# A change to a kernel

A Trainium2 kernel in raw Bass. Each change is traced through the code before it is run; then its result is given, and at the end why.

## The inputs

From the reference program:

~~~python
D_MODEL = 1024
BATCH = 1
SEQ = 1024
DEPTH = 1
DEC_BATCH = 8
DEC_SEQ = 4
PAST_LEN = 8192
PAGE_SIZE = 128
S5_WIDTH = D_MODEL // 4
S5_GROUP = 16
S5_GROUPS = S5_WIDTH // S5_GROUP
S5_STATE = 64
S5_DT_MIN = 1e-3
S5_DT_MAX = 1e-1
RW_WIDTH = D_MODEL // 2
RW_HEAD = 64
RW_HEADS = RW_WIDTH // RW_HEAD
RW_DECAY_LORA = 32
RW_AAA_LORA = 32
RW_GATE_LORA = 64
RW_COLS = 3 * RW_WIDTH + RW_DECAY_LORA + RW_AAA_LORA + RW_GATE_LORA
RW_SPLITS = (RW_WIDTH, 2 * RW_WIDTH, 3 * RW_WIDTH, 3 * RW_WIDTH + RW_DECAY_LORA,
             3 * RW_WIDTH + RW_DECAY_LORA + RW_AAA_LORA)
RW_GN_EPS = 1e-5 * RW_HEAD
HG_WIDTH = D_MODEL // 4
HG_HEAD = 64
HG_HEADS = HG_WIDTH // HG_HEAD
HG_CHUNK = 16
HG_GATE_FLOOR = 1e-30
N_BRANCH = 3
IN_COLS = S5_WIDTH + RW_COLS + 4 * HG_WIDTH + N_BRANCH * D_MODEL
D_FF = 256 * ((8 * D_MODEL // 3 + 255) // 256)
CONV_W = 3
RMS_EPS = 1e-6
F32 = jnp.float32
kernel_name = 'hybrid_s5_rwkv7_hgrn2_convffn_step'
~~~

The reference program's inputs, by name, type and shape:

~~~text
x_prompt: float32 [1, 1024, 1024]
x_sample: float32 [8, 4, 1024]
c_prompt: float32 [1, 1024]
c_sample: float32 [8, 1024]
state_s5: float32 [1, 8, 16, 64, 2]
state_rwkv_shift: float32 [1, 8, 1664]
state_rwkv: float32 [1, 8, 8, 64, 64]
state_hgrn: float32 [1, 8, 4, 64, 64]
state_ffn_conv: float32 [1, 8, 2, 5632]
w_ada: float32 [1, 1024, 6144]
b_ada: float32 [1, 6144]
g_mix: float32 [1, 1024]
g_ffn: float32 [1, 1024]
w_in: float32 [1, 1024, 6016]
s5_lambda_re: float32 [1, 16, 64]
s5_lambda_im: float32 [1, 16, 64]
s5_log_dt: float32 [1, 16]
s5_b_re: float32 [1, 16, 64, 16]
s5_b_im: float32 [1, 16, 64, 16]
s5_c_re: float32 [1, 16, 16, 64]
s5_c_im: float32 [1, 16, 16, 64]
s5_d: float32 [1, 256]
s5_w_glu: float32 [1, 256, 256]
s5_b_glu: float32 [1, 256]
rw_mu: float32 [1, 1664]
rw_w0: float32 [1, 512]
rw_w2: float32 [1, 32, 512]
rw_a0: float32 [1, 512]
rw_a2: float32 [1, 32, 512]
rw_g2: float32 [1, 64, 512]
rw_k_k: float32 [1, 512]
rw_k_a: float32 [1, 512]
rw_r_k: float32 [1, 8, 64]
rw_ln_w: float32 [1, 512]
rw_ln_b: float32 [1, 512]
hg_lb: float32 [1, 256]
hg_norm: float32 [1, 256]
w_lift_a: float32 [1, 256, 1024]
w_lift_b: float32 [1, 512, 1024]
w_lift_c: float32 [1, 256, 1024]
w_out: float32 [1, 1024, 1024]
w_up: float32 [1, 1024, 5632]
conv_w: float32 [1, 3, 5632]
conv_b: float32 [1, 5632]
w_down: float32 [1, 2816, 1024]
final_g: float32 [1024]
~~~

## The kernel

This version passes the check below. Parts that the changes do not touch are left out, as marked.

~~~python
import math
from contextlib import ExitStack
import concourse.bass as bass
from concourse import mybir
F32 = mybir.dt.float32
BF16 = mybir.dt.bfloat16
ALU = mybir.AluOpType
ACT = mybir.ActivationFunctionType
MUL, ADD, SUB, MAX = ALU.mult, ALU.add, ALU.subtract, ALU.max
P = 128
D = 1024
KT = D // P
TP = 1024
NS, LS = 8, 4
TS = NS * LS
T = TP + TS
# ... lines 17 to 26 left out
FF = 2816
FT = FF // P
# ... lines 29 to 32 left out
LEVELS = 6
# ... lines 34 to 40 left out
HT = T // 2
HG = HT // 2
# ... lines 43 to 50 left out
HALVES = ((0, 10), (10, 22))
# ... lines 52 to 62 left out
def two_level(n):
    return 2 * n not in (HALVES[0][0], HALVES[1][0])
def weight_chunks():
# ... lines 66 to 74 left out
    for m0, m1 in HALVES:
        out += [("up", m, PRODUCTS * len(SUBBED) + len(FLAT_AT) if two_level(m // 2) else 2 * PRODUCTS)
                for m in range(m0, m1, 2)]
        out += [("down", (m0, c), PRODUCTS) for c in range(4)]
    return out
def trunk(nc, I, O):
# ... lines 81 to 83 left out
    with ctx:
# ... lines 85 to 94 left out
        mixer = sb("mixer", [P, 1820])
        mixer_at = [0]
        def mix_sb(*shape):
            n = math.prod(shape)
            a = mixer[:, mixer_at[0]:mixer_at[0] + n]
# ... lines 100 to 126 left out
        def sem(name):
            if name not in sems:
                sems[name] = ctx.enter_context(nc.semaphore(name))
            return sems[name]
# ... lines 131 to 219 left out
        UL = 2 + T + 6 * NS
        Uab = [Yf[:, UL * i:UL * (i + 1)] for i in range(4)]
        Cb = Yf[:, 4 * UL:4 * UL + T]
# ... lines 223 to 225 left out
        BT2, BT3, BT1 = carve(0, 4, HT), carve(2112, 4, HT), carve(4224, 4, HT)
        B11, B12, B21, B22 = (hT[:, 4 * a:4 * a + 4, HT * b:HT * (b + 1)] for a in range(2) for b in range(2))
# ... lines 228 to 244 left out
        def wsrc(kind, c):
# ... lines 246 to 272 left out
            m1 = dict(HALVES)[m0]
            return [(0, m1 - m0, 256, w_down[P * m0:P * m1, 256 * q:256 * (q + 1)])]
# ... lines 275 to 333 left out
            return slice(RCH * n, RCH * (n + 1))
        rs9 = hT[:, 0, 0:XQ]
        def in_two(x):
            return x.rearrange("p (g t) -> p g t", g=2)
        M11, M12, M21, M22 = (MG[:, 4 * a:4 * a + 4, HT * b:HT * (b + 1)] for a in range(2) for b in range(2))
        hflat = hT[:, :, :].rearrange("p a b -> p (a b)")
        MT2, MT3, MT1 = (four(hflat[:, 2112 * i:2112 * (i + 1)]) for i in range(3))
        MT4 = M12
        SM = [S124[0], [four(hflat[:, 6336 + 512 * i:6848 + 512 * i]) for i in range(3)]]
        part = [Yf[:, HT * i:HT * (i + 1)] for i in range(3)]
        def out_blocks(r):
            w = wslot(index[("out", r // 2)], 0, 8, 512)
            return [w[:, 4 * b:4 * b + 4, P * (2 * (r % 2) + a):P * (2 * (r % 2) + a + 1)]
                    for a in range(2) for b in range(2)]
        def out_product(r, x):
            return signals[index[("out", r // 2)]] + PRODUCTS * (r % 2) + x
        def blocks(r):
            w = wslot(index[("up", 2 * (r // 2))], 2048 * (r % 2), 8, 256)
            return [w[:, 4 * b:4 * b + 4, P * a:P * (a + 1)] for a in range(2) for b in range(2)]
        def product(r, x):
            return signals[index[("up", 2 * (r // 2))]] + PRODUCTS * (r % 2) + x
        def sub_product(n, x, q):
            return signals[index[("up", 2 * n)]] + SUB_AT[x] + SUB_ORDER.index(q) + 1
        def flat_product(r, x):
            return signals[index[("up", 2 * (r // 2))]] + FLAT_AT[r % 2, x] + 1
        def nth(n):
            return sum(two_level(i) for i in range(n))
        def w_sum(n, k):
            behind = not two_level(n - 1)
            late = (k > 4) + (k > 8) + (k > 15) if behind else 3
            return W_SUMS * nth(n) + (9 if n < HALVES[1][0] // 2 else 15) + late + k
        def inputs_back():
            return W_SUMS * nth(HALVES[1][0] // 2) + 15
        def first_tap(r, a):
            return 4 * (r - (1 if r < HALVES[0][1] else 3)) + 2 * a
        def u_at(r, a):
            return 5 * (r // 2) + 2 + 2 * (r % 2) + a
        def taps(r, a):
            s, p = r % 2, 2 * (r // 2) + a
            u = Uab[2 * s + a]
            f = FFh[:, p - (0 if p < HALVES[0][1] else HALVES[1][0]), :]
            return u, (Cb if s else f), f, FT * s + p
        def states_bank(n):
            return 0 if two_level(n) else 6
        def rows_bank(n):
            return 1 if n + 1 < FT // 2 and two_level(n + 1) else 7
        def sums_before(r):
            return 16 + 4 * sum(not two_level(q // 2) for q in range(r))
        quarter = lambda x: x.rearrange("p (k c) -> p k c", k=2)
        piece = [carve(24220 + HT * i, HT) for i in range(7)] + [resets_f[:, 0:HT], mixer[:, 0:HT]]
        t_sums = {x: [quarter(piece[3 * i + q]) for q in range(3)] for i, x in enumerate(SUBBED)}
        lower = {6: carve(22112, HT), 7: mixer[:, HT:2 * HT], 4: mixer[:, 2 * HT:3 * HT]}
        cst = carve(27916, 64)
        def sub_sums(kk):
            at = 6336 + 1024 * (kk % 2)
            return [quarter(carve(at + 256 * i, 256)) for i in range(4)]
        def sub_weights(n, x):
            if x == 4:
                pair_ = [blocks(2 * n + i)[3] for i in range(2)]
            elif x == 6:
                pair_ = [S124[i][1] for i in range(2)]
            else:
                pair_ = [blocks(2 * n + i)[2] for i in range(2)]
            x11, x12, x21, x22 = (p_[:, k:k + 2, :] for p_ in pair_ for k in (0, 2))
            s1, s2, s4, s3 = sub_sums(3 * nth(n) + SUBBED.index(x))
            return x11, x12, x21, x22, s1, s2, (s3 if x == 6 else x21), s4
        def sub_inputs(x):
            b = {6: BT2, 7: BT3, 4: BT4}[x]
            return b[:, 0:2, 0:HG], b[:, 0:2, HG:HT], b[:, 2:4, 0:HG], b[:, 2:4, HG:HT]
        def homes(n, x):
            e, o = Uab[0], Uab[1]
            up_ = {6: e[:, 2 + HT:2 + T], 7: o[:, 2:2 + HT], 4: e[:, 2:2 + HT]}[x]
            return up_[:, 0:HG], up_[:, HG:HT], lower[x][:, 0:HG], lower[x][:, HG:HT]
        def slots(r):
            return [2 * ((x - r) % 3) for x in range(3)]
        def out_slots(r):
            return slots(r) if r else [6, 2, 4]
        def corner(r, a, b):
            u = Uab[2 * (r % 2) + a]
            return in_two(u[:, 2 + HT * b:2 + HT * (b + 1)])
# ... lines 414 to 419 left out
        tiles = lambda x: x.rearrange("p (k c) -> p k c", c=HT)
        def down_in(half, a, b, k0, k1):
            K = down_k(half)
            return FFh[:, K * a + k0:K * a + k1, HT * b:HT * (b + 1)]
        def down_k(half):
            m0, m1 = HALVES[half]
            return (m1 - m0) // 2
        def down_t1(half, k0, k1):
            if k1 <= 4:
                return tiles((carve(21056, 4 * HT), carve(6336, 4 * HT))[half])[:, k0:k1, :]
            assert k0 >= 4
            return tiles(Yf[:, 7392 + (0 if half else HT):8448])[:, k0 - 4:k1 - 4, :]
# ... lines 432 to 435 left out
        def down_part(half):
            home = (Yf[:, 6064:6064 + 3 * HT], hflat[:, 6336:6336 + 3 * HT])[half]
            return [home[:, HT * i:HT * (i + 1)] for i in range(3)]
        def down_blocks(half, c):
            K = down_k(half)
            w = wslot(index[("down", (HALVES[half][0], c))], 0, 2 * K, 256)
            return [w[:, K * b:K * b + K, P * a:P * (a + 1)] for a in range(2) for b in range(2)]
        def down_s(half, c):
            i, K = index[("down", (HALVES[half][0], c))], down_k(half)
# ... lines 445 to 452 left out
        DOWN_SUMS = 22
        T1_MADE, T2_EARLY, T2_MADE, T3_MADE, T4_MADE = 6, 7, 8, 9, 10
        def down_sum(half, c, n):
            return DOWN_SUMS * half + n + (0 if c == 0 else 10 + 4 * (c - 1))
        def down_product(half, c, n):
            return signals[index[("down", (HALVES[half][0], c))]] + n
        def down_ev(half, c, n):
            return 28 + 7 * (4 * half + c) + n
        def p12_of(r, n):
            return 4 + sum(1 if two_level(q // 2) else 2 for q in range(r)) + n + (4 if r >= HALVES[0][1] else 0)
        def p1_moved(half, c):
            return p12_of(HALVES[half][1], 0) + c + 1 - (0 if half else 4)
        block = ctx.enter_context(nc.Block())
        @block.sync
        def _(sp):
# ... lines 468 to 566 left out
            for i in range(index[("out", 1)], len(chunks)):
                k, c, _ = chunks[i]
                weights(i)
                if k == "down" and c == (0, 0):
                    sp.wait_ge(sem("x_moved"), 16 * KT)
                    sp.wait_ge(sem("gemm_done"), sub_product(HALVES[0][1] // 2 - 1, 4, SUB_ORDER[-1]))
# ... lines 573 to 577 left out
                elif k == "up" and c == HALVES[1][0]:
                    x_back(6)
                    x_back(7)
                elif k == "down" and c[0] and c[1] == 1:
                    for m in range(KT):
                        sp.wait_ge(sem(f"x_put{m % 2}"), 64)
                        if m == 6:
                            sp.wait_ge(sem("ff_ready"), FT)
# ... lines 586 to 604 left out
        def _(pool):
            done = {"step": 0}
            def step(ins):
                done["step"] += 1
                ins.then_inc(sem("pool_step"), 1)
                pool.wait_ge(sem("pool_step"), done["step"])
# ... lines 611 to 703 left out
            def d_step(half, out, a, b, op):
                done["d"] = done.get("d", 0) + 1
                pool.tensor_tensor(out, a, b, op).then_inc(sem("dn_sums"), 1)
                pool.wait_ge(sem("dn_sums"), DOWN_SUMS * half + done["d"] - 6 * half)
# ... lines 708 to 729 left out
            for n in range(FT // 2):
# ... lines 731 to 736 left out
                E, O_ = 2 * n, 2 * n + 1
                i = index[("up", E)]
                AE, AO = blocks(E), blocks(O_)
                if not two_level(n - 1):
                    pool.wait_ge(sem(f"w_in{i % 2}"), loads[i])
                    w_step(AE[2], AE[0], AE[2], SUB)
                    w_step(AO[2], AO[0], AO[2], SUB)
                    pool.wait_ge(sem("s_sums"), sums_before(E))
                    pool.wait_ge(sem("gemm_done"), product(E - 1, 2))
                    w_step(S124[0][1], AE[3], AE[2], SUB)
                    w_step(S124[1][1], AO[3], AO[2], SUB)
                    if n > 1:
                        for q in range(2):
                            pool.wait_ge(sem(f"x_put{q}"), 64)
                    fourth_input(6, E - 1, 2)
                    sub_set(n, 6)
                    fourth_input(7, E - 1, 4)
                    sub_set(n, 7)
                    w_step(S124[0][0], S124[0][1], AE[0], ADD)
                    w_step(S124[0][2], AE[1], S124[0][1], SUB)
                    pool.wait_ge(sem("gemm_done"), product(E - 1, 5))
                    w_step(S124[1][0], S124[1][1], AO[0], ADD)
                    fourth_input(4, E - 1, 6)
                    pool.wait_ge(sem("gemm_done"), product(E - 1, 7))
                    w_step(S124[1][2], AO[1], S124[1][1], SUB)
                pool.wait_ge(sem("gemm_done"), sub_product(n, 6, SUB_ORDER[-1]))
                sub_set(n, 4)
                if E + 2 in (HALVES[0][1], HALVES[1][1]):
                    half = (HALVES[0][1], HALVES[1][1]).index(E + 2)
                    K, i = down_k(half), index[("down", (HALVES[half][0], 0))]
                    pool.wait_ge(sem(f"w_in{i % 2}"), loads[i])
                    pool.wait_ge(sem("gemm_done"), flat_product(E, 3))
                    S1, S2, S4 = down_s(half, 0)
                    D11, D12, D21, D22 = down_blocks(half, 0)
                    d_step(half, S1, D21, D22, ADD)
# ... lines 772 to 778 stand in the diff
                    for k0, k1 in ((0, 4), (4, K)):
                        d_step(half, down_t1(half, k0, k1), down_in(half, 0, 1, k0, k1), down_in(half, 0, 0, k0, k1), SUB)
                    continue
                i = index[("up", E + 2)]
                AE, AO = blocks(E + 2), blocks(E + 3)
                pool.wait_ge(sem(f"w_in{i % 2}"), loads[i])
                pool.wait_ge(sem("gemm_done"), sub_product(n, 7, SUB_ORDER[-1]))
                w_step(AE[2], AE[0], AE[2], SUB)
                w_step(AO[2], AO[0], AO[2], SUB)
                w_step(S124[0][1], AE[3], AE[2], SUB)
                w_step(S124[1][1], AO[3], AO[2], SUB)
                sub_set(n + 1, 6)
                pool.wait_ge(sem("gemm_done"), sub_product(n, 4, SUB_ORDER[-1]))
                sub_set(n + 1, 7)
                w_step(S124[0][0], S124[0][1], AE[0], ADD)
                pool.wait_ge(sem("gemm_done"), flat_product(E, 3))
                w_step(S124[0][2], AE[1], S124[0][1], SUB)
                pool.wait_ge(sem("gemm_done"), flat_product(O_, 5))
                w_step(S124[1][0], S124[1][1], AO[0], ADD)
                pool.wait_ge(sem("gemm_done"), flat_product(O_, 3))
                w_step(S124[1][2], AO[1], S124[1][1], SUB)
        @block.tensor
        def _(pe):
            readers = {}
            last_read = {}
            def take(*banks):
                for b in banks:
                    if b in last_read:
                        pe.wait_ge(sem(last_read[b][0]), last_read[b][1])
            def give(name, *banks):
                readers[name] = readers.get(name, 0) + 1
# ... lines 810 to 828 left out
            def gates_part(c, n, k0, k1, b=None):
                b = 6 + n % 2 if b is None else b
# ... lines 831 to 1134 left out
            for j in range(4):
# ... lines 1136 to 1273 left out
                last = LEVELS - 1
# ... lines 1275 to 1284 left out
                for l in range(1, last):
# ... lines 1286 to 1292 left out
                zt(last, 0)
                zt(last, 1)
# ... lines 1295 to 1297 left out
                for s in range(2):
                    pe.wait_ge(sem("zt_ev"), level_at(j, last, s))
# ... lines 1300 to 1497 left out
            def multiply(b, A, B, first=True, last=True):
                for g in range(2):
                    for k in range(4):
                        m = mm(pb[b + g][:, 0:HG], A[:, k, :], B[:, k, HG * g:HG * (g + 1)], first and k == 0, last and k == 3)
                m.then_inc(sem("gemm_done"), 1)
            one2, acc2 = sq2[:, 0, :], sq2[:, 1, :]
            def squared(src, half, first=False, last=False):
                for g in range(2 * half, 2 * half + 2):
                    m = mm(pb[4 + g][:, 0:HG], ones[:], src[:, HG * g:HG * (g + 1)], first, last)
                if last:
# ... lines 1508 to 1548 left out
            squared(rstd2, 0, last=True)
# ... lines 1550 to 1552 left out
            squared(one2, 1, last=True)
# ... lines 1554 to 1563 left out
            def first_pair():
# ... lines 1565 to 1590 left out
                pe.wait_ge(sem("comb"), 2)
                pe.wait_ge(sem("h_ready"), 10)
                multiply(w, A22, BT4)
                for b, at in ((z, 1), (x, 3), (y, 4), (w, 5)):
                    last_read[b] = last_read[b + 1] = ("comb", at)
# ... lines 1596 to 1603 left out
            def sub_level(n, x):
# ... lines 1605 to 1608 left out
                def sub(b, A, B, first=True, last=True):
                    for k in range(2):
                        m = mm(pb[b][:, 0:HG], A[:, k, :], B[:, k, :], first and k == 0, last and k == 1)
# ... lines 1612 to 1631 left out
            def two_level_group(n):
                E, O_ = 2 * n, 2 * n + 1
# ... lines 1634 to 1639 left out
                pe.wait_ge(sem("comb"), 5 * E + 1)
# ... lines 1641 to 1646 left out
                pe.wait_ge(sem("comb"), 5 * E + 3)
                multiply(2, S4, B22, False, True)
                for b, at in ((0, ("p12_ev", p12_of(E, 1))), (2, ("comb", 5 * E + 5))):
                    last_read[b] = last_read[b + 1] = at
                A11, A12 = blocks(O_)[0:2]
# ... lines 1652 to 1659 left out
                pe.wait_ge(sem("comb"), 5 * O_ + 1)
                multiply(4, A12, B21, False, True)
                pe.wait_ge(sem("w_sums"), w_sum(n, 16))
                pe.wait_ge(sem("comb"), 5 * O_ + 3)
                multiply(6, S4, B22, False, True)
                for b, at in ((4, ("p12_ev", p12_of(O_, 1))), (6, ("comb", 5 * O_ + 5))):
                    last_read[b] = last_read[b + 1] = at
            def pair(r):
# ... lines 1668 to 1682 left out
                pe.wait_ge(sem("comb"), 5 * r + 1)
# ... lines 1684 to 1687 left out
                pe.wait_ge(sem("comb"), 5 * r + 3)
                multiply(y, S4, B22, False, True)
                for b, at in ((x, 4), (y, 5), (z, 2)):
                    last_read[b] = last_read[b + 1] = ("comb", 5 * r + at)
            def token_sums(b, x, first, last, *tiles):
                for i in tiles:
                    n = xrows(i)
                    m = mm(pb[b][0:n, i:i + 1], sq3[:, x, P * i:P * i + n], ones[:, 0:1], first and i == tiles[0], last)
# ... lines 1696 to 1707 left out
            def down_pair(half, c):
                m0, m1 = HALVES[half]
                K = down_k(half)
                made = DOWN_SUMS * half
# ... lines 1712 to 1714 left out
                x, y, z = slots(m1 + c)
                def inner(b, A, B, k0=0, k1=K, first=True, last=True):
                    for g in range(2):
                        for k in range(k0, k1):
                            m = mm(pb[b + g][:, 0:HG], A[:, k, :], B(k)[:, 0, HG * g:HG * (g + 1)],
                                   first and k == 0, last and k == K - 1)
# ... lines 1721 to 1725 left out
                pe.wait_ge(sem("ff_ready"), m0 + K)
                take(x, x + 1)
                inner(x, A11, B11, last=False).then_inc(sem("gemm_done"), 1)
                pe.wait_ge(sem("dn_sums"), down_sum(half, c, 1))
                pe.wait_ge(sem("dn_sums"), made + T1_MADE)
                take(y, y + 1)
                inner(y, S1, T1, last=False).then_inc(sem("gemm_done"), 1)
                pe.wait_ge(sem("dn_sums"), down_sum(half, c, 2))
                early = K - 2 if c == 0 else 0
                if early:
                    pe.wait_ge(sem("dn_sums"), made + T2_EARLY)
                    take(z, z + 1)
                    inner(z, S2, T2, 0, early)
                    pe.wait_ge(sem("ff_ready"), m1 - 2)
                    pe.wait_ge(sem("p12_ev"), p1_moved(half, c))
                    inner(x, A12, B21, 0, early, first=False)
                    pe.wait_ge(sem("dn_sums"), made + T2_MADE)
# ... lines 1743 to 1745 left out
                pe.wait_ge(sem("ff_ready"), m1)
                pe.wait_ge(sem("p12_ev"), p1_moved(half, c))
                inner(x, A12, B21, early, K, first=False).then_inc(sem("gemm_done"), 1)
                pe.wait_ge(sem("dn_sums"), down_sum(half, c, 3))
                if c == 0:
                    pe.wait_ge(sem("dn_sums"), made + T3_MADE)
                pe.wait_ge(sem("res_ev"), down_ev(half, c, 1))
                inner(z, A21, T3).then_inc(sem("gemm_done"), 1)
                if c == 0:
                    pe.wait_ge(sem("dn_sums"), made + T4_MADE)
                pe.wait_ge(sem("res_ev"), down_ev(half, c, 2))
                inner(x, A22, T4).then_inc(sem("gemm_done"), 1)
                pe.wait_ge(sem("dn_sums"), down_sum(half, c, 4))
# ... lines 1759 to 1765 left out
            for half, (m0, m1) in enumerate(HALVES):
                for mt_ in range(m0, m1, 2):
# ... lines 1768 to 1780 left out
                for c in range(4):
                    down_pair(half, c)
                    if half and c == 1:
                        last_rows(FT // 2 - 1)
# ... lines 1785 to 1807 left out
        def _(act):
            done = [0]
            def step(ins):
                done[0] += 1
                ins.then_inc(sem("act_step"), 1)
                act.wait_ge(sem("act_step"), done[0])
# ... lines 1814 to 1940 left out
            flat = s5out.rearrange("p a b c -> p (a b c)")
            act.dma_start(O["s5_p"].rearrange("l n g p c -> (l n) (g p c)"), flat[0:1, :]).then_inc(sem("row_stored"), 16)
            act.dma_start(O["s5_s"].rearrange("l n g p c -> (l n) (g p c)"), flat[1:NSEQ, :]).then_inc(sem("row_stored"), 16)
# ... lines 1944 to 2084 left out
            halves = (slice(0, HT), slice(HT, T))
# ... lines 2086 to 2104 left out
            for a, cols in enumerate((slice(0, HT), slice(HT, TP))):
# ... lines 2106 to 2125 left out
            def decode_rows(r):
# ... lines 2127 to 2131 left out
                act.wait_ge(sem("comb"), 5 * (r + 1))
# ... lines 2133 to 2135 left out
                    copy(dec_of(u)[:, :, 0:2], cst[:, 16 * src:16 * src + 16].rearrange("p (n r) -> p n r", r=2))
                    copy(dec_of(u)[:, :, 2:], u[:, 2 + TP:2 + T].rearrange("p (n t) -> p n t", t=LS))\
                        .then_inc(sem("u_in"), 1)
                act.wait_ge(sem("u_in"), u_at(r, 1))
            def state_rows(r):
                n, s = r // 2, r % 2
                if n and not s:
                    rows_out(n - 1)
                for a in range(2):
                    u = Uab[2 * s + a]
                    src = 2 * s + a
                    copy(cob[:, src, 0:2], u[:, TP:TP + 2])
                    copy(cob[:, src, 2:18].rearrange("p (n r) -> p n r", r=2), dec_of(u)[:, :, 4:6])\
                        .then_inc(sem("cob_made"), 1)
                act.wait_ge(sem("cob_made"), 2 * (r + 1))
            def gelu(p):
                act.wait_ge(sem("conv_a"), p + 1)
                f = FFh[:, p - (0 if p < HALVES[0][1] else HALVES[1][0]), :]
                nc.scalar.activation(f, f, ACT.Gelu_apprx_tanh).then_inc(sem("gelu_done"), 1)
            def x_put(*tiles_):
                for m in tiles_:
                    act.dma_start(xres[m], xring[:, m % 2, :]).then_inc(sem(f"x_put{m % 2}"), 16)
            def sub_copies(n, x):
                kk = 3 * nth(n) + SUBBED.index(x)
                home = homes(n, x)[0]
                act.wait_ge(sem("gemm_done"), sub_product(n, x, 1))
                copy(home, pb[4][:, 0:HG]).then_inc(sem("sub_copied"), 1)
                act.wait_ge(sem("gemm_done"), sub_product(n, x, 2))
                act.wait_ge(sem("sub_ev"), 5 * kk + 1)
                copy(home, pb[4][:, 0:HG]).then_inc(sem("sub_copied"), 1)
            def prompt_first(r, a):
                u, c, f, ch = taps(r, a)
                act.wait_ge(sem("comb"), 5 * (r + 1))
                if r % 2:
                    act.wait_ge(sem("ff_ready"), r - 1 + a)
                nc.scalar.activation(c[:, 0:TP], u[:, 0:TP], ACT.Identity, scale=par("conv_w0", ch), bias=par("conv_b", ch))\
                    .then_inc(sem("first_taps"), 1)
            def decode_first(r, a):
                u, c, f, ch = taps(r, a)
                nc.scalar.activation(dec4(c[:, TP:T]), dec_of(u)[:, :, 0:LS], ACT.Identity, scale=par("conv_w0", ch),
                                     bias=par("conv_b", ch)).then_inc(sem("first_taps"), 1)
            def two_level_group(n):
                E, O_, Q = 2 * n, 2 * n + 1, 2 * n - 1
                decode_rows(Q)
                act.wait_ge(sem("u_used"), 2 * Q)
                sub_copies(n, 6)
                prompt_first(Q, 0)
                decode_first(Q, 0)
                state_rows(Q)
                sub_copies(n, 7)
                prompt_first(Q, 1)
                decode_first(Q, 1)
                sub_copies(n, 4)
                act.wait_ge(sem("gemm_done"), flat_product(E, 2))
                act.wait_ge(sem("comb"), 5 * E + 4)
                copy(corner(E, 0, 0), ps[:, 0:2, 0:HG]).then_inc(sem("p12_ev"), 1)
                act.wait_ge(sem("p12_ev"), p12_of(E, 1))
                prompt_first(E, 0)
                decode_rows(E)
                decode_first(E, 0)
                state_rows(E)
                act.wait_ge(sem("comb"), 5 * O_ + 1)
                prompt_first(E, 1)
                decode_first(E, 1)
                gelu(E)
                act.wait_ge(sem("gemm_done"), flat_product(O_, 2))
                act.wait_ge(sem("u_used"), 2 * E)
                copy(corner(O_, 0, 0), ps[:, 4:6, 0:HG]).then_inc(sem("p12_ev"), 1)
                act.wait_ge(sem("p12_ev"), p12_of(O_, 1))
                gelu(O_)
            act.wait_ge(sem("mg_ready"), KT + 4)
            for half, (m0, m1) in enumerate(HALVES):
                for r in range(m0, m1):
                    if two_level(r // 2):
                        if r % 2 == 0:
                            two_level_group(r // 2)
                        continue
                    x, y, z = slots(r)
                    turned = r > m0 and r % 2 == 1
                    if r > m0:
                        decode_rows(r - 1)
                    if r:
                        act.wait_ge(sem("gemm_done"), product(r, 1))
                        if r >= 2:
                            act.wait_ge(sem("u_used"), 2 * (r - 1))
                        copy(corner(r, 0, 1), ps[:, x:x + 2, 0:HG]).then_inc(sem("p12_ev"), 1)
                    if r > m0:
                        state_rows(r - 1)
                    if turned:
                        gelu(r - 1)
                    act.wait_ge(sem("gemm_done"), product(r, 3))
                    copy(corner(r, 0, 0), ps[:, x:x + 2, 0:HG]).then_inc(sem("p12_ev"), 1)
                    if turned:
                        gelu(r)
                decode_rows(m1 - 1)
                state_rows(m1 - 1)
                for c in range(4):
                    x, y, z = slots(m1 + c)
                    act.wait_ge(sem("gemm_done"), down_product(half, c, 1))
                    act.wait_ge(sem("res_ev"), down_ev(half, c, 0))
                    copy(in_two(down_part(half)[0]), ps[:, x:x + 2, 0:HG]).then_inc(sem("p12_ev"), 1)
                    if half and c == 1:
                        rows_out(FT // 2 - 1)
                    if half == 0 and c:
                        x_put(2 * c - 2, 2 * c - 1)
                if half == 0:
                    act.wait_ge(sem("res_ev"), down_ev(0, 3, 7))
                    x_put(KT - 2, KT - 1)
            def y_out(i, half):
                n = xrows(i)
                act.wait_ge(sem("y_turned"), 2 * i + half + 1)
                nc.scalar.activation(yrow[0:n, i, 512 * half:512 * (half + 1)], pb[2 * ((i + 1) % 3) + half][0:n, :], ACT.Copy,
                                     scale=rs9[0:n, i:i + 1]).then_inc(sem("y_right"), 1)
            root(rs9[:, 0:4], 12)
            act.wait_ge(sem("rs_ready"), 14)
            for i in range(Y_BOTH):
                for half in range(2):
                    y_out(i, half)
            root(rs9[:, 4:XQ], 13, preload=False)
            act.wait_ge(sem("rs_ready"), 15)
            for i in range(Y_BOTH, XQ):
                y_out(i, 1)
            for name, n in (("row_stored", 64), ("mixer_stored", 384), ("ring_stored0", 768),
                            ("ring_stored1", 704)):
                act.wait_ge(sem(name), n)
        @block.vector
        def _(dve):
            counts = {}
            v = nc.vector
            def step(ins, name="dve_step"):
                counts[name] = counts.get(name, 0) + 1
                ins.then_inc(sem(name), 1)
                dve.wait_ge(sem(name), counts[name])
# ... lines 2269 to 2271 left out
            def tt(out, a, b, op):
                return v.tensor_tensor(out, a, b, op)
# ... lines 2274 to 2326 left out
            first_cols, second_cols = slice(0, HT), slice(HT, T)
# ... lines 2328 to 2348 left out
            def normed_half(half):
                cols = (slice(0, HT), slice(HT, T))[half]
# ... lines 2351 to 2609 left out
            flat = lambda x: (x[:, 0:TP], dec4(x[:, TP:T]))
            chunked = lambda x: (x[:, 0:TP].rearrange("p (c t) -> p c t", t=RCH), dec4(x[:, TP:T]))
            def mix(z, tile, tmp, dst, name):
# ... lines 2613 to 2615 left out
                for o, a, b in zip(flat(tmp), zprev(z), zcur(z)):
# ... lines 2617 to 2619 left out
                for i, (o, a, b) in enumerate(zip(dst, flat(tmp), zcur(z))):
# ... lines 2621 to 2624 left out
            mix(Z[0], 12, Kc, flat(Lx), "lora_mixed")
# ... lines 2626 to 2637 left out
            for j in range(4):
                z_at = lambda n: (11 + 3 * j + n) * G
                dve.wait_ge(sem("z_ev"), z_at(1))
                mix(Z[2], 4 + j, CW, flat(Kc), "mixed")
# ... lines 2642 to 2656 left out
                mix(Z[1], j, T2, flat(Rc), "mixed")
# ... lines 2658 to 2692 left out
                last = LEVELS - 1
                for l in range(1, LEVELS):
                    for s in range(2):
                        if l < last:
# ... lines 2697 to 2701 left out
                        if l < last:
# ... lines 2703 to 2796 left out
                else:
                    k = n - 4
                    step(tt(MT2[:, k], M22[:, k], MT1[:, k], SUB), "mg_ready" if k == 3 else "dve_step")
                    step(tt(MT3[:, k], M22[:, k], M12[:, k], SUB), "mg_ready" if k == 3 else "dve_step")
                    step(tt(MT4[:, k], MT2[:, k], M21[:, k], SUB), "mg_ready" if k == 3 else "dve_step")
            dve.wait_ge(sem("mod_rest"), 8)
            scales(1)
            def sums(r, lo, hi):
                i = index[("up", 2 * (r // 2))]
                dve.wait_ge(sem(f"w_in{i % 2}"), loads[i])
                four_sums(blocks(r), S124[r % 2], lo, hi)
            def down_sums(half, c, lo, hi):
                i = index[("down", (HALVES[half][0], c))]
                dve.wait_ge(sem(f"w_in{i % 2}"), loads[i])
                four_sums(down_blocks(half, c), down_s(half, c), lo, hi, "dn_sums")
            def tap(o, src, k, ch, name="dve_step"):
                wk = par(f"conv_w{k}", ch)
                if k == 0:
                    ins = v.tensor_scalar(o, src, wk, par("conv_b", ch), MUL, ADD)
                else:
                    ins = stt(o, src, wk, o, MUL, ADD)
                step(ins, name)
            def prompt_tap(r, a, k):
                u, c, f, ch = taps(r, a)
                tap(c[:, 0:TP], u[:, k:k + TP], k, ch)
            def decode_taps(r, a):
                u, c, f, ch = taps(r, a)
                dve.wait_ge(sem("u_in"), u_at(r, a))
                for k in range(3):
                    tap(dec4(c[:, TP:T]), dec_of(u)[:, :, k:k + LS], k, ch, "u_used" if k == 2 else "dve_step")
            def conv_end(r, a):
                u, c, f, ch = taps(r, a)
                if r % 2:
                    dve.wait_ge(sem("gelu_done"), 2 * (r // 2) + a + 1)
                    step(tt(f, f, Cb, MUL), "ff_ready")
                else:
                    step(v.memset(res_t[:, 0:1], 0.0), "conv_a")
            def conv(r, a):
                for k in range(3):
                    prompt_tap(r, a, k)
                decode_taps(r, a)
                conv_end(r, a)
            def combined(r, x, out, a, b, op):
                dve.wait_ge(sem("gemm_done"), product(r, x))
                step(tt(out, a, ps[:, b:b + 2, 0:HG], op), "comb")
            dve.wait_ge(sem("x_in0"), 64 + 16 * KT)
            def first_combined(x, y, z, c12, c21, c22):
                w = 6
                dve.wait_ge(sem("gemm_done"), product(0, 5))
                step(tt(c21, c12, ps[:, z:z + 2, 0:HG], ADD))
                step(tt(c12, c12, ps[:, z:z + 2, 0:HG], ADD), "comb")
                step(tt(c12, c12, ps[:, w:w + 2, 0:HG], ADD), "comb")
                step(tt(c12, c12, ps[:, y:y + 2, 0:HG], ADD))
                sums(1, 0, 2)
                combined(0, 6, c21, c21, x, ADD)
                combined(0, 6, c22, c21, y, ADD)
                sums(1, 2, 4)
                combined(0, 7, c21, c21, w, SUB)
            def sub_first(n, x):
                kk = 3 * nth(n) + SUBBED.index(x)
                q11, q12, q21, q22 = homes(n, x)
                dve.wait_ge(sem("sub_copied"), 2 * kk + 1)
                dve.wait_ge(sem("gemm_done"), sub_product(n, x, 6))
                step(tt(q12, q11, pb[5][:, 0:HG], ADD), "sub_ev")
                dve.wait_ge(sem("gemm_done"), sub_product(n, x, 7))
                step(tt(q21, q12, pb[6][:, 0:HG], ADD), "sub_ev")
                dve.wait_ge(sem("gemm_done"), sub_product(n, x, 5))
                step(tt(q22, q21, pb[7][:, 0:HG], ADD), "sub_ev")
            def sub_second(n, x):
# ... lines 2866 to 2870 left out
            def flat(r, x, out, a, b, op):
                dve.wait_ge(sem("gemm_done"), flat_product(r, x))
                step(tt(out, a, ps[:, b:b + 2, 0:HG], op), "comb")
            def prompt_rest(r, a, k):
                dve.wait_ge(sem("first_taps"), first_tap(r, a) + 1)
                prompt_tap(r, a, k)
            def decode_rest(r, a):
                u, c, f, ch = taps(r, a)
                dve.wait_ge(sem("first_taps"), first_tap(r, a) + 2)
                for k in range(1, 3):
                    tap(dec4(c[:, TP:T]), dec_of(u)[:, :, k:k + LS], k, ch, "u_used" if k == 2 else "dve_step")
            def two_level_group(n, half, last):
                E, O_, Q = 2 * n, 2 * n + 1, 2 * n - 1
                c11, c12, c21, c22 = (corner(E, a, b) for a in range(2) for b in range(2))
                dve.wait_ge(sem("p12_ev"), p12_of(E, 0))
                sub_first(n, 6)
                prompt_rest(Q, 0, 1)
                sub_second(n, 6)
                dve.wait_ge(sem("sub_copied"), 2 * (3 * nth(n) + 1))
                flat(E, 1, c12, c12, 0, ADD)
                prompt_rest(Q, 0, 2)
                decode_rest(Q, 0)
                sub_first(n, 7)
                conv_end(Q, 0)
                sub_second(n, 7)
                dve.wait_ge(sem("sub_copied"), 2 * (3 * nth(n) + 2))
                step(tt(c21, c21, c12, ADD), "comb")
                prompt_rest(Q, 1, 1)
                prompt_rest(Q, 1, 2)
                decode_rest(Q, 1)
                flat(E, 5, c22, c21, 2, ADD)
                sub_first(n, 4)
                sub_second(n, 4)
                conv_end(Q, 1)
                dve.wait_ge(sem("sub_copied"), 2 * (3 * nth(n) + 3))
                step(tt(c21, c21, c11, SUB), "comb")
                flat(E, 3, c12, c12, 2, ADD)
                c11, c12, c21, c22 = (corner(O_, a, b) for a in range(2) for b in range(2))
                dve.wait_ge(sem("p12_ev"), p12_of(E, 1))
                prompt_rest(E, 0, 1)
                prompt_rest(E, 0, 2)
                decode_rest(E, 0)
                conv_end(E, 0)
                flat(O_, 1, c12, in_two(lower[6]), 4, ADD)
                step(tt(c21, in_two(lower[7]), c12, ADD), "comb")
                flat(O_, 5, c22, c21, 6, ADD)
                step(tt(c21, c21, in_two(lower[4]), SUB), "comb")
                prompt_rest(E, 1, 1)
                prompt_rest(E, 1, 2)
                decode_rest(E, 1)
                conv_end(E, 1)
                if last:
                    early_t2(half)
                flat(O_, 3, c12, c12, 6, ADD)
            def early_t2(half):
# ... lines 2926 to 2932 stand in the diff
                step(stt(x, from_[:, 0:TP - HT], gt[:, 0:1], x, MUL, ADD))
                step(tt(d, dec4(from_[:, TP - HT:HT]), gt[:, 1:].unsqueeze(2).to_broadcast([P, NS, LS]), MUL))
                return tt(home[:, TP:T], home[:, TP:T], res_t[:], ADD)
            def first_half(home, gt, from_):
                x = in_two(home[:, 0:HT])
                return stt(x, from_, gt[:, 0:1], x, MUL, ADD)
            for r in range(4):
                x, y, z = (ps[:, b:b + 2, 0:HG] for b in out_slots(r))
                u2, v_, c22 = (in_two(a) for a in part)
                m = 2 * r
                dve.wait_ge(sem("p12_ev"), r + 1)
                dve.wait_ge(sem("gemm_done"), out_product(r, 2))
                step(tt(u2, u2, y, ADD), "res_ev")
                dve.wait_ge(sem("gemm_done"), out_product(r, 3))
                step(first_half(xT[:, m, :], MOD[:, 16 + m, :], x), "res_ev")
                if r == 3:
                    one, acc = sq2[:, 0, 0:HT], sq2[:, 1, 0:HT]
                    step(tt(one, xT[:, m, 0:HT], xT[:, m, 0:HT], MUL))
                    step(tt(acc, acc, one, ADD), "acc_ready")
                dve.wait_ge(sem("gemm_done"), out_product(r, 4))
                step(tt(v_, u2, z, ADD), "res_ev")
                if r < 3:
                    out_sums(r + 1, 0, 2)
                else:
                    sums(0, 0, 2)
                dve.wait_ge(sem("gemm_done"), out_product(r, 5))
                step(tt(c22, v_, y, ADD), "res_ev")
                if r < 3:
                    out_sums(r + 1, 2, 4)
                else:
                    sums(0, 2, 4)
# ... lines 2964 to 2982 left out
            def down_pair(half, c):
                K, m1 = down_k(half), HALVES[half][1]
                x, y, z = (ps[:, b:b + 2, 0:HG] for b in slots(m1 + c))
# ... lines 2986 to 2997 left out
                if c == 0:
                    step(tt(down_in(half, 0, 1, 0, K), down_t2(half, 0, K), down_in(half, 1, 0, 0, K), SUB), "dn_sums")
# ... lines 3000 to 3024 left out
                    last_squares(m)
                    last_squares(m + 1)
            def padded():
                for i in range(4):
                    step(v.memset(Uab[i][:, 0:2], 0.0))
            padded()
            step(v.memset(res_t[:, 0:1], 0.0), "mg_ready")
            for half, (m0, m1) in enumerate(HALVES):
                K = down_k(half)
                for r in range(m0, m1):
                    x, y, z = slots(r)
                    c11, c12, c21, c22 = (corner(r, a, b) for a in range(2) for b in range(2))
                    if two_level(r // 2):
                        if r % 2 == 0:
                            two_level_group(r // 2, half, r == m1 - 2)
                        continue
                    if r > m0:
                        conv(r - 1, 0)
                    dve.wait_ge(sem("p12_ev"), p12_of(r, 1))
                    if r == 0:
                        first_combined(x, y, z, c12, c21, c22)
                        continue
                    combined(r, 2, c12, c12, y, ADD)
                    if r > m0:
                        conv(r - 1, 1)
                    combined(r, 4, c21, c12, z, ADD)
                    if r % 2 == 0:
                        sums(r + 1, 0, 2)
                    combined(r, 5, c22, c21, y, ADD)
                    if r % 2 == 0:
                        sums(r + 1, 2, 4)
                    combined(r, 6, c21, c21, x, SUB)
                    combined(r, 7, c12, c12, y, ADD)
                dve.wait_ge(sem("p12_ev"), p12_of(m1 - 1, 1))
                conv(m1 - 1, 0)
                conv(m1 - 1, 1)
                dve.wait_ge(sem("cob_made"), 2 * m1)
                for k in range(K - 2, K):
                    step(tt(down_t2(half, k, k + 1), down_in(half, 1, 1, k, k + 1), down_t1(half, k, k + 1), SUB),
                         "dn_sums" if k == K - 1 else "dve_step")
                step(tt(down_t3(half, 0, K), down_in(half, 1, 1, 0, K), down_in(half, 0, 1, 0, K), SUB), "dn_sums")
                for c in range(4):
                    down_pair(half, c)
                if half == 0:
                    sums(m1, 0, 4)
                    padded()
            dve.wait_ge(sem("sq_done"), 5)
            token_var(6, 4, XQ)
            for i in range(Y_BOTH, XQ):
                n = xrows(i)
                dve.wait_ge(sem("rs_ready"), 14 if i < 4 else 15)
                dve.wait_ge(sem("y_turned"), 2 * i + 1)
                step(v.tensor_scalar(yrow[0:n, i, 0:512], pb[2 * ((i + 1) % 3)][0:n, :], rs9[0:n, i:i + 1], None, MUL), "y_left")
def build(nc, args):
    I = dict(zip(_INS, args[:len(_INS)]))
    O = dict(zip(("y_p", "y_s", "s5_p", "sh_p", "rw_p", "hg_p", "cv_p", "s5_s", "sh_s", "rw_s", "hg_s", "cv_s"),
                 args[len(_INS):]))
    trunk(nc, I, O)
_INS = ['x_prompt', 'x_sample', 'c_prompt', 'c_sample', 'state_s5', 'state_rwkv_shift', 'state_rwkv', 'state_hgrn',
        'state_ffn_conv', 'w_ada', 'b_ada', 'g_mix', 'g_ffn', 'w_in', 's5_lambda_re', 's5_lambda_im', 's5_log_dt',
        's5_b_re', 's5_b_im', 's5_c_re', 's5_c_im', 's5_d', 's5_w_glu', 's5_b_glu', 'rw_mu', 'rw_w0', 'rw_w2',
        'rw_a0', 'rw_a2', 'rw_g2', 'rw_k_k', 'rw_k_a', 'rw_r_k', 'rw_ln_w', 'rw_ln_b', 'hg_lb', 'hg_norm',
        'w_lift_a', 'w_lift_b', 'w_lift_c', 'w_out', 'w_up', 'conv_w', 'conv_b', 'w_down', 'final_g']
_OUTS = [((1, 1024, 1024), 'float32'), ((8, 4, 1024), 'float32'),
         ((1, 1, 16, 64, 2), 'float32'), ((1, 1, 1664), 'float32'), ((1, 1, 8, 64, 64), 'float32'),
         ((1, 1, 4, 64, 64), 'float32'), ((1, 1, 2, 5632), 'float32'),
         ((1, 8, 16, 64, 2), 'float32'), ((1, 8, 1664), 'float32'), ((1, 8, 8, 64, 64), 'float32'),
         ((1, 8, 4, 64, 64), 'float32'), ((1, 8, 2, 5632), 'float32')]
def kernel(**inputs):
    import numpy as _np
# ... lines 3095 to 3109 left out
~~~

## The check

Each version is built for the chip and then run in the instruction-level simulator with its race detector on. The run must end, and the outputs must be finite and agree with the reference within bounds. A version can fail by a data race, a semaphore race, a deadlock, NaN or inf, wrong values, a read of memory that it has not written, or a refusal by the build. The simulator fills memory that was never written with NaN and refuses most reads of bytes that still belong to an earlier tile. The race detector takes semaphore waits and drains, with what follows from them, as order. Queue order serves between TensorE's matmuls and transposes, except in the row-tile case below; on another engine it does not order a compute instruction's write after an earlier compute instruction's read, whatever the distance. It also counts as data races, when nothing orders them, two engines on one PSUM bank and 32-partition quadrant, reads included; two matmuls from different row tiles of one tiling mode into one bank and quadrant; and two Pool instructions in which different Q7 cores both read or both write the same 16 partitions, the cores being counted from each operand's start partition. A wait on an engine's compute instruction covers its earlier compute instructions. Most reads of SBUF or PSUM bytes last written under another tensor's name are refused, padding included.

## Change 1, to the kernel above

~~~diff
--- before.py
+++ after.py
@@ -772,7 +772,7 @@
                     d_step(half, S2, S1, D11, SUB)
                     d_step(half, D21, D11, D21, SUB)
                     d_step(half, S4, D12, S2, SUB)
-                    pool.wait_ge(sem("comb"), 5 * O_ + 3)
+                    pool.wait_ge(sem("comb"), 5 * O_ + 1)
                     if half:
                         for q in range(2):
                             pool.wait_ge(sem(f"x_put{q}"), 64)
@@ -2926,7 +2926,7 @@
                 K, m1 = down_k(half), HALVES[half][1]
                 dve.wait_ge(sem("cob_made"), 2 * (m1 - 1))
                 counts["dn_sums"] = DOWN_SUMS * half + T1_MADE
-                dve.wait_ge(sem("dn_sums"), counts["dn_sums"])
+                dve.wait_ge(sem("dn_sums"), DOWN_SUMS * half + T1_MADE - 1)
                 step(tt(down_t2(half, 0, K - 2), down_in(half, 1, 1, 0, K - 2), down_t1(half, 0, K - 2), SUB), "dn_sums")
             def second_half(home, gt, from_):
                 d, x = dec4(res_t[:]), home[:, HT:TP]
~~~

### Trace

1. Hunk 1: Pool's wait before the two `down_t1` writes drops from `comb` 5*O_+3 to 5*O_+1. It concerns the T1 storage (`carve(21056, 4*HT)`, `carve(6336, 4*HT)`, and the tail of `Yf` from 7920 or 7392). Hunk 2: in `early_t2`, VectorE's wait on `dn_sums` drops from DOWN_SUMS*half+6 to DOWN_SUMS*half+5. `counts["dn_sums"]` still starts at +6. No shape or slot changes.

2. Hunk 1, what does +3 cover that +1 does not? In the two-level group for O_, `comb` goes: `flat(O_, 1, c12, in_two(lower[6]), ...)` is +1, the step reading `lower[7]` is +2, `flat(O_, 5, ...)` is +3, the step reading `lower[4]` is +4, and `flat(O_, 3, ...)` is +5.

3. Overlaps for half 0, with HT = 1056/2 = 528: T1's first piece spans 21056 to 23168. `lower[6] = carve(22112, HT)` is 22112 to 22640, inside it. Its last printed reader is the +1 instruction, so +1 closes that overlap. `lower[7]` and `lower[4]` live in `mixer`, which T1 does not touch. The +3 step takes its second operand from PSUM and the rest from `Uab`.

4. Half 1: T1 at 6336 to 8448 overlaps `sub_sums` (6336 to 8384). Those are TensorE operands of sub products. Pool has already passed `flat_product(E, 3)`, and `sub_product(n, 6, ...)` before `sub_set(n, 4)`. The exact product order is in omitted lines, but neither threshold of `comb` is a statement about those operands beyond what TensorE has run by O_'s first flat product. The `Yf` tails at 7392 and 7920 lie above `Uab` (up to 4424) and `Cb` (up to 5480). The location of `BT4` is not printed and is not guessed at. Hunk 1 shows no fault.

5. Hunk 2, data side. Pool's `d_step` increments for `dn_sums` in half 0 are S1 = 1, S2 = 2, D21 = 3, S4 = 4, T1 (0,4) = 5, T1 (4,K) = 6. `early_t2` reads `down_t1(half, 0, K - 2)`. With K = 5 this is columns 0 to 3, and with K = 6 it is 0 to 4. Both sit wholly in the first T1 piece, made at 5 (27 in half 1). The operand bytes are therefore written before the read; no data race arises from T2's own input.

6. Hunk 2, semaphore side. After the wait for 5, `step(tt(...), "dn_sums")` on VectorE attaches an increment to the same semaphore. Formerly it could only be the seventh. Is it still ordered after Pool's sixth? Pool runs `ins.then_inc(sem("dn_sums"), 1)` for T1 (4,K) and then waits for 6 (`DOWN_SUMS * half + done["d"] - 6 * half`, with done = 6). VectorE's other waits just before are `cob_made` 2*(m1-1), from ScalarE, and those in `decode_rest` and `conv_end`, from ScalarE too. None follows from Pool's sixth step. The two increments are unordered.

7. Consequence on paper, half 0: the semaphore is at 5, Pool's T1 (4,5) subtraction is in flight, and VectorE's T2 completes first and makes 6. Pool's wait for 6 is now met by VectorE's increment instead of its own. TensorE's `pe.wait_ge(sem("dn_sums"), made + T1_MADE)` is also for 6, and can pass on the same increment while T1's last tile is unwritten; `inner(y, S1, T1, ...)` then reads k = 4 too early. VectorE's own wait for 7 still needs both, so nothing hangs.

8. Half 1: done runs 7 to 12 and the waits are 23 to 28. VectorE waits for 27 and increments; Pool's wait for 28 is ambiguous in the same way. TensorE waits for 22+6 = 28 likewise.

9. Does some other edge save it, such as Pool's T1 (4,K) finishing before `comb` reaches a value? Pool waits on `comb`, but after this point no printed increment from Pool goes to VectorE other than `dn_sums`. Pool's last `w_sums` steps come before the d steps. Nothing closes it.

10. Weighing: hunk 1 looks harmless. Hunk 2 keeps T2's inputs correct but lets two engines increment `dn_sums` without order while Pool and TensorE wait for the value that either can supply. A possible early read of T1's last tile is secondary and follows from that ambiguous wait. Build, space and operands are unaffected, and final totals are the same, so no hang. The forecast is a semaphore race, met first at the sixth step of half 0.

Verdict before the run: it fails with a semaphore race (chance of passing: 4 in 100).

### Result

The version failed with a semaphore race.

~~~text
SemaphoreRace: DVE (I-18207) increments semaphore 149:dn_sums from 6 to 7 and is not ordered after Pool (I-1045)'s wait for it >= 6, which can be met by Pool (I-1043) (incremented it to 6) and also by this update: on hardware the wait may pass after either.
~~~

## Trying a fix

Steps 6 and 7 found this fault: Pool I-1043 is `d_step` for T1 (4,K), I-1045 its wait for 6, DVE I-18207 the T2 step. A repair must order that increment after Pool's sixth while T2 may still start at 5.

~~~diff
--- before.py
+++ after.py
@@ -2928,5 +2928,7 @@
                 counts["dn_sums"] = DOWN_SUMS * half + T1_MADE
                 dve.wait_ge(sem("dn_sums"), DOWN_SUMS * half + T1_MADE - 1)
-                step(tt(down_t2(half, 0, K - 2), down_in(half, 1, 1, 0, K - 2), down_t1(half, 0, K - 2), SUB), "dn_sums")
+                step(tt(down_t2(half, 0, K - 2), down_in(half, 1, 1, 0, K - 2), down_t1(half, 0, K - 2), SUB))
+                dve.wait_ge(sem("dn_sums"), counts["dn_sums"])
+                step(v.memset(res_t[:, 0:1], 0.0), "dn_sums")
             def second_half(home, gt, from_):
                 d, x = dec4(res_t[:]), home[:, HT:TP]
~~~

T2 runs after 5 (27) and completes on `dve_step`; the memset that makes 7 (29) starts only after Pool's 6 (28). It is then ordered after every increment Pool and TensorE count, and covers T2. The total stays the same, and `conv_end` already uses the same memset of `res_t`. What remains is the unprinted storage of `down_t2` and hunk 1's earlier T1 writes, which the first fault could have hidden; both look likely sound. Chance of passing: 87 in 100.

The patched version passed the check.

The pass confirms that T2 may start at 5 (27 in half 1) once its increment waits for Pool's sixth, and that hunk 1's `5 * O_ + 1` holds beside it; hunk 1 was not run alone, and the patched version was not run on a chip. The patch cures the fault and keeps both early starts, at the price of a small `memset` and two more waits on VectorE: the one for `counts["dn_sums"]` and T2's own on `dve_step`. No other printed place needs mending.

## Why change 1 failed

The rule: for a wait for at least a count, an increment that it did not count is safe when it is ordered after the wait, or after the increments that the wait counted. An update ordered after neither that can meet the wait in place of a counted increment races, even if the data it stands for is ready.

Before the change one line, the wait for `counts["dn_sums"]`, did both jobs: it covered T2's input and held back VectorE's increment until Pool's sixth. Only the second job needed the full count.

On a chip TensorE's `made + T1_MADE` could pass early and `inner(y, S1, T1, ...)` read an unfinished last piece. That is possible from the code but not run.

The trace in hindsight. Step 6 decided it: two unordered increments with a wait for 6 between them. The recount agrees: six Pool steps, waits 1 to 6 in half 0 and 23 to 28 in half 1.

Step 6 misplaces one wait: it lists those in "`decode_rest` and `conv_end`" among the waits just before. The last `conv_end` calls there have r = E, which is even, so they wait for no other engine; the `gelu_done` waits belong to Q, earlier. The conclusion stands.

Step 9 says that Pool's last `w_sums` steps come before the d steps. That holds for half 1 only: after half 0's d steps Pool's loop goes on to the `w_step` calls of the second half's groups. Those come later than the sixth step and no wait of `early_t2` is for them, so they order nothing here.

Step 5's "columns 0 to 3" and "0 to 4" hold as slice bounds: tiles 0 to 2 and 0 to 3.

Step 4 rested partly on the left-out product order and left the home of `BT4` open. The patched version keeps `5 * O_ + 1` and passed, which agrees with its reading of hunk 1.

To carry over. When a wait on a semaphore that several engines increment is lowered or removed, take each increment that comes after it and each wait that does not count that increment. Where the increment can meet the wait in place of one that the wait counts, it must still be ordered after the wait or after the increments that the wait counts, even if the data it stands for is already complete.
